# A change to a kernel

A Trainium2 kernel in Tile. Each change is traced through the code before it is run; then its result is given, and at the end why.

## The inputs

From the reference program:

~~~python
D_MODEL = 1024
BATCH = 1
SEQ = 256
DEPTH = 4
N_MIXERS = 3
BLOCK = 128
N_BUCKETS = 32
MAX_DISTANCE = 128
N_BIAS_CH = 16
DA_HEADS = 8
DA_QK_DIM = 64
DA_V_DIM = 2 * DA_QK_DIM
SB_HEADS = 16
SB_DIM = D_MODEL // SB_HEADS
SW_Q_HEADS = 16
SW_KV_HEADS = 4
SW_DIM = 64
SW_WINDOW = 128
D_FF = 2752
CONV_W = 3
EPS = 1e-6
NEG = -1e30
N_A = (DEPTH + 2) // 3
N_B = (DEPTH + 1) // 3
N_C = DEPTH // 3
DEPTH_2 = 1
D_MIX = D_MODEL
N_ATTN_HEADS = 8
ATTN_HEAD_DIM = 64
D_ATTN = N_ATTN_HEADS * ATTN_HEAD_DIM
D_POOL = D_MIX - D_ATTN
POOL_WINDOWS = (2, 4, 8, 16)
N_POOL_GROUPS = len(POOL_WINDOWS)
POOL_GROUP_DIM = D_POOL // N_POOL_GROUPS
D_IN = 3 * D_ATTN + D_POOL
MOBA_BLOCK = 256
MOBA_TOPK = 3
Q_CHUNK = 32
N_MEM = 256
XA_HEADS = 4
XA_HEAD_DIM = D_MODEL // XA_HEADS
D_FF_2 = 2816
MACARON_WEIGHT = 0.5
RMS_EPS = 1e-6
_drawn_inputs = setup_inputs
def setup_inputs(seed=0):
    out = dict(first_inputs(seed))
    for name, value in second_inputs(seed + 1).items():
        if name != "x":
            out[name + "_2"] = value
    return out
def setup_inputs(seed=0):
    import zlib
    import numpy as np
    out = dict(_drawn_inputs(seed))
    spreads = {}
    factors = {'sw_sinks': 4.658}
    for name, (base, spread) in spreads.items():
        noise = np.random.default_rng([zlib.crc32(name.encode()), seed]).standard_normal(out[name].shape)
        drawn = base * np.exp(spread * noise) if base else spread * noise
        out[name] = __import__('jax').numpy.asarray(drawn.astype(out[name].dtype))
    for name, factor in factors.items():
        out[name] = (out[name] * factor).astype(out[name].dtype)
    return out
~~~

## The kernel

This version passes the check below. Parts that the changes do not touch are left out, as marked.

~~~python
import math
from contextlib import ExitStack, contextmanager
import numpy as np
import concourse.bacc as bacc
import concourse.bass as bass
import concourse.tile as tile
from concourse import bass_utils, mybir
F32 = mybir.dt.float32
F32R = mybir.dt.float32r
AF = mybir.ActivationFunctionType
OP = mybir.AluOpType
AX = mybir.AxisListType
PSUM = bass.MemoryType.PSUM
DRAM = bass.MemoryType.DRAM
P = 128
T = 256
D = 1024
KT = 8
DEPTH = 4
D_FF = 2752
D_FF2 = 2816
NEG = -1e30
EPS = 1e-6
N_UNITS = 564
N_CHUNKS = N_UNITS // 2
PLAN = [
    dict(steps=(14, 15, 11, 0, 9, 0, 9, 2, 9, 2, 12), last=(18, 7, 9, 1, 4, 1, 7, 11, 5, 1, 6), q=(2, 6), k=(5, 2),
         q_hi="A", k_hi="V", k_lo="AA"),
    dict(steps=(14, 9, 3, 7, 4, 9, 2), last=(17, 8, 1, 8, 4, 9, 2), q=(2, 8), k=(2, 5), q_hi="A", k_hi="V", k_lo="AV"),
    dict(steps=(13, 8, 6, 4, 11, 8), last=(15, 8, 6, 0, 8, 2), q=(2, 8), k=(1, 8), q_hi="A", k_hi="A", k_lo="AA",
         norm="VVAV"),
    dict(steps=(14, 15, 11, 0, 9, 3, 9, 2, 9, 1, 12), last=(18, 7, 9, 1, 4, 0, 7, 11, 5, 1, 6), q=(2, 4), k=(6, 2),
         q_hi="A", k_hi="V", k_lo="AA"),
]
MIX_PLAN = dict(steps=(7, 13, 9, 7, 19, 1), last=(6, 17, 9, 10, 2, 7), norm="VVVV")
R_WAIT = (0, 4)
AHEAD = (3, 4, 4, 4)
XA_STEPS = (0, 13, 3, 6)
PACE = dict(mix=13, xa=8, ffn2=3)
NORM_AT = (24, 12, 16, 11)
V_AT = (6, 5, 4, 6)
POST_AT = (4, 3)
LAG = (9, 7, 8, 9)
WARM = 12
DIRECT_LAG = 7
GAINS = (
    ["attn_norm%d" % i for i in range(DEPTH)] + ["ffn_norm%d" % i for i in range(DEPTH)]
    + ["final_norm", "ffn1_pre_g_2", "ffn1_post_g_2", "mix_pre_g_2", "mix_post_g_2", "xa_pre_g_2",
       "mem_g_2", "xa_post_g_2", "ffn2_pre_g_2", "ffn2_post_g_2"]
)
GAIN_COL = {n: KT * i for i, n in enumerate(GAINS)}
SUBLN_COL = KT * len(GAINS)
PSCALE_COL = SUBLN_COL + 2
SINK_COL = PSCALE_COL + 4
CONV_COL = SINK_COL + 32
N_UP = 43
N_VEC = CONV_COL + DEPTH * 4 * N_UP
SW_HEADS = []
for _p in range(2):
    for _r in range(4):
        SW_HEADS.append((8 * _p + _r, 8 * _p + 4 + _r))
def up_cols(i):
    if i < 21:
        return [np.arange(128 * i, 128 * i + 128), np.arange(D_FF + 128 * i, D_FF + 128 * i + 128)]
    a = np.arange(128 * 21, D_FF)
    return [np.concatenate([a, D_FF + a])]
def t5_bucket(dist):
    d = np.maximum(dist, 0)
    large = 16 + (np.log(np.maximum(d, 1).astype(np.float32) / 16) / math.log(8.0) * 16).astype(np.int32)
    return np.where(d < 16, d, np.minimum(large, 31))
class Act:
    def __init__(self, hl, stacked=None):
        self.hl, self.h, self.l, self.done, self.stacked = hl, hl[:, 0], hl[:, 1], set(), stacked
class Net:
    def __init__(self, tc, ctx, A):
        self.tc = tc
        self.nc = tc.nc
        self.A = A
        self.side = []
        self.made = {}
        pool = lambda n, b, **k: ctx.enter_context(tc.tile_pool(name=n, bufs=b, **k))
        self.const = pool("const", 1)
        self.res = pool("res", 1)
        self.stage = pool("stage", 4)
        self.wsp = pool("wsp", 5)
        self.tmp = pool("tmp", 2)
        self.pu = pool("pu", 3, space=PSUM)
        self.psd = pool("psd", 5, space=PSUM)
        self.dram = pool("dram", 1, space=DRAM)
        self.rec = []
# ... lines 91 to 102 left out
    def dma_to(self, c):
        while self.n_dma <= min(c, N_CHUNKS - 1):
            i = self.n_dma
            t = self.stage.tile([P, 2048], F32, tag="stage", name="stage")
# ... lines 107 to 113 left out
            else:
                n = 2 if i == 1 else 1
                for q in range(n):
                    qs = slice(q * 2048 // n, (q + 1) * 2048 // n)
                    self.nc.sync.dma_start(out=t[:, qs], in_=self.A["w"][i, :, qs])
                    if i == 1 and q == 0:
                        self.nc.sync.dma_start(out=self.x[:, 6:8], in_=self.A["xT"][:, 6:8])
            self.chunks[i] = t
            self.n_dma += 1
    def split_to(self, u):
        while self.n_split <= min(u, N_UNITS - 1):
            self.dma_to(self.n_split // 2 + 3)
            gen = self.split_next(1024, self.lag)
            self.spawn(gen, next(gen))
    def split_next(self, step, lag=0):
        nc = self.nc
        i = self.n_split
        src = self.chunks[i // 2][:, (i % 2) * 1024:(i % 2) * 1024 + 1024]
        hi = self.wsp.tile([P, 1024], F32R, tag="whi", name="whi")
        lo = self.wsp.tile([P, 1024], F32R, tag="wlo", name="wlo")
        self.wunits[i] = (hi, lo)
        self.n_split += 1
        for o in range(0, 1024, step):
            s = slice(o, o + step)
            nc.scalar.activation(hi[:, s], src[:, s], AF.Copy)
            if lag:
                yield lag
            nc.vector.tensor_tensor(lo[:, s], src[:, s], hi[:, s].bitcast(F32), OP.subtract)
            yield 0
    def take(self, n=1):
        u, o = divmod(self.pos, 8)
        assert o + n <= 8
        if o <= 4 < o + n or o == 4:
            self.split_to(u + self.AHEAD)
            self.wunits.pop(u - 1, None)
        self.pos += n
        hi, lo = self.wunits[u]
        return hi[:, o * 128:(o + n) * 128], lo[:, o * 128:(o + n) * 128]
    def wblock(self, name, idx, rows, cols):
        self.rec.append((name, idx, rows, cols))
        return self.take(1)
    def mm(self, out, lhsT, rhs, start, stop):
        self.nc.tensor.matmul(out, lhsT, rhs, start=start, stop=stop, skip_group_check=True)
    def fm(self, specs, act, kts, first=True, last=True, rows=None, wide=False):
        ah, al = act.h, act.l
        for kt in kts:
            rw = rows[kt] if rows is not None else np.arange(128 * kt, 128 * kt + 128)
            while kt not in act.done:
                self.tick(act)
            for out, name, idx, cols, clear in specs:
                hi, lo = self.wblock(name, idx, rw, cols)
                start, stop = first and clear and kt == kts[0], last and kt == kts[-1]
                if wide:
                    if kt == act.stacked:
                        self.mm(out[:, 0], hi, ah[:, kt], start, False)
                        self.mm(out[:, 0], lo, al[:, kt], False, stop)
                    else:
                        self.mm(out, hi, act.hl[:, :, kt], start, False)
                        self.mm(out[:, 0], lo, ah[:, kt], False, stop)
                else:
                    self.mm(out, hi, ah[:, kt], start, False)
                    self.mm(out, hi, al[:, kt], False, False)
                    self.mm(out, lo, ah[:, kt], False, stop)
                self.tick()
    def tm(self, outs, name, idx, cols, act):
        ah, al = act.h, act.l
        n = len(cols) // 128
        shared = n == 2
        for kt in range(KT):
# ... lines 183 to 186 left out
            for t in range(2):
                ts = slice(128 * t, 128 * t + 128)
                self.mm(outs[t], ah[:, kt, ts], hi, kt == 0 and not (shared and t), False)
                self.mm(outs[t], al[:, kt, ts], hi, False, False)
                self.mm(outs[t], ah[:, kt, ts], lo, False, kt == KT - 1)
            self.tick()
    def spawn(self, gen, delay=0, act=None):
        self.side.append([self.pos + delay, gen, act])
    def tick(self, force=False):
        for item in list(self.side):
            if item in self.side and (force is True or item[0] <= self.pos or force and item[2] is force):
                try:
                    item[0] = self.pos + next(item[1])
                except StopIteration:
                    self.side.remove(item)
    def drain(self):
        while self.side:
            self.tick(True)
    def ubank(self):
        return self.pu.tile([P, 512], F32, tag="u", name="u")
    def sbank(self):
        return self.psd.tile([P, 512], F32, tag="s", name="s")
    def gain(self, name, j):
        c = GAIN_COL[name] + j
        return self.vec[:, c:c + 1]
    def pin(self):
        self.nc.scalar.preload_act_table_set("natural_log_exp_and_others")
    def zero(self, out):
        rows, n = out.shape[0], out.shape[-1]
        src = self.ones[P - rows:, 0:1].to_broadcast([rows, n])
        self.nc.scalar.activation(out, src, AF.Copy, scale=0.0)
    def exp_ln(self, out, in_, func, **kw):
        self.nc.scalar.activation(out, in_, func, **kw)
    def silu(self, out, in_):
        self.nc.scalar.activation(out, in_, AF.Silu)
    def new_act(self, tag="xt", pool=None):
        pool = pool or self.res
        return Act(pool.tile([P, 2, KT, T], F32R, tag=tag, name=tag))
    def scaled_split(self, act, j, src, gcol):
        nc = self.nc
        h, l = act.h, act.l
        act.done.add(j)
        nc.scalar.activation(h[:, j], src, AF.Copy, scale=gcol)
        nc.vector.scalar_tensor_tensor(l[:, j], src, gcol, h[:, j].bitcast(F32), op0=OP.mult, op1=OP.subtract)
    def sumsq(self, j, src, n=KT, scale=None, key="ss", late=False):
        nc = self.nc
        kw = {} if scale is None else {"scale": scale}
        if j == 0:
            self.acc[key] = self.tmp.tile([P, T], F32, tag="acc" + key, name="acc" + key, bufs=1)
            nc.scalar.activation(self.acc[key], src, AF.Square, **kw)
            return lambda: None
        sq = self.tmp.tile([P, T], F32, tag="sq", name="sq")
# ... lines 239 to 243 left out
        def add():
            nc.vector.tensor_tensor(self.acc[key], self.acc[key], sq, OP.add)
            self.summed[key] = j + 1
        return add
    def ones_sum(self, acc):
        ps = self.sbank()
        self.mm(ps[:, :T], self.ones, acc, True, self.late is None)
        if self.late is not None:
            self.mm(ps[:, :T], self.ones, self.late, False, True)
            self.late = None
        return ps[:, :T]
    def rsqrt_of(self, out, src, scale):
        nc = self.nc
        ln = self.tmp.tile([P, T], F32, tag="ln", name="ln", bufs=1)[:, 0:out.shape[-1]]
        self.exp_ln(ln, src, AF.Ln, scale=scale, bias=self.eps)
        self.exp_ln(out, ln, AF.Exp, scale=-0.5)
    def norm_r(self, key="ss"):
        r = self.tmp.tile([P, T], F32, tag="r", name="r")
        if key == "direct":
            self.rsqrt_of(r, self.total, 1.0 / D)
            return r
        assert self.summed.pop(key) == KT
        self.rsqrt_of(r, self.ones_sum(self.acc[key]), 1.0 / D)
        return r
    def start_norm(self, f=None, tok=False, delay=10, wait=0):
        self.r = self.rq = self.rtok = None
        def gen():
            while self.summed.get("ss") != KT:
                yield 1
            yield wait
            self.r = self.norm_r()
            if f is not None:
                self.rq = self.tmp.tile([P, T], F32, tag="rq", name="rq", bufs=1)
                self.nc.scalar.activation(self.rq, self.r, AF.Copy, scale=f)
            yield 8
            if tok:
                self.rtok = self.tok_r(self.r)
        self.spawn(gen(), delay)
    def start_direct(self):
        self.r = None
        def gen():
            while self.total is None:
                yield 1
            self.r = self.norm_r("direct")
        self.spawn(gen(), 8)
    def tok_r(self, r):
        ps = self.sbank()
        for t in range(2):
            self.nc.tensor.transpose(ps[:, 128 * t:128 * t + 128], r[:, 128 * t:128 * t + 128], self.ident)
        rt = self.tmp.tile([P, 2], F32, tag="rtok", name="rtok")
        self.nc.vector.tensor_copy(rt, ps[:, 0:T].rearrange("p (t c) -> p t c", t=2)[:, :, 0])
        return rt
    def feed(self, act, j, g, split=True):
        nc, src, gcol = self.nc, self.x[:, j], self.gain(g, j)
        nc.scalar.activation(act.h[:, j], src, AF.Copy, scale=gcol)
        add = self.sumsq(j, src)
        def low():
            nc.vector.scalar_tensor_tensor(act.l[:, j], src, gcol, act.h[:, j].bitcast(F32), op0=OP.mult,
                                           op1=OP.subtract)
            act.done.add(j)
            add()
            yield 0
        self.spawn(low(), 1, act)
    def out_proj(self, name, idx, act, rows, evac, order=tuple(range(KT))):
        cols = [np.arange(128 * c, 128 * c + 128) for c in range(KT)]
        banks = [self.ubank() for _ in range(3)]
        at = lambda c: banks[c // 2][:, (c % 2) * T:(c % 2) * T + T]
        def step(cs, i):
            self.fm([(at(c), name, idx, cols[c], c % 2 == 0) for c in cs], act, order[i:i + 1], i == 0, i == KT - 1,
                    rows=rows)
# ... lines 314 to 325 left out
    def residual_evac(self, act, g):
        def evac(c, ps):
            self.nc.vector.tensor_tensor(self.x[:, c], self.x[:, c], ps, OP.add)
            self.feed(act, c, g)
        return evac
    def copy(self, e, out, in_):
        if e == "A":
            self.nc.scalar.activation(out, in_, AF.Copy)
        else:
            self.nc.vector.tensor_copy(out, in_)
    def q_parts(self, pool, ps):
        q = self.scaled(pool, ps, self.rq, "q", 2)
        plan = self.plan
        qs = pool.tile([P, 2, T], F32R, tag="qs", name="qs")
        def gen():
            self.copy(plan["q_hi"], qs, q.unsqueeze(1).to_broadcast([P, 2, T]))
            yield plan["q"][1]
            for j in range(2):
                own, other = slice(64 * j, 64 * j + 64), slice(64 - 64 * j, 128 - 64 * j)
                nc = self.nc
                nc.vector.tensor_tensor(qs[other, j], q[own], qs[own, j].bitcast(F32), OP.subtract)
            self.made[id(qs)] = qs
        self.spawn(gen(), plan["q"][0])
        return qs
    def k_parts(self, pool, ps, tag="", bufs=2):
        k = self.scaled(pool, ps, self.r, "k", 2)
        plan = self.plan
        ks = pool.tile([P, 2, T], F32R, tag="ks" + tag, name="ks" + tag, bufs=bufs)
        kl = self.klow[self.n_klow % len(self.klow)]
        self.n_klow += 1
        def gen():
            self.copy(plan["k_hi"], ks, k.unsqueeze(1).to_broadcast([P, 2, T]))
            yield plan["k"][1]
            for j in range(2):
                own, other = slice(64 * j, 64 * j + 64), slice(64 - 64 * j, 128 - 64 * j)
                self.nc.vector.tensor_tensor(kl[own, j], k[own], ks[own, j].bitcast(F32), OP.subtract)
                self.copy(plan["k_lo"][j], ks[other, j], ks[own, j])
            self.made[id(ks)] = ks
        self.spawn(gen(), plan["k"][0])
        return ks, kl
    def parts_made(self, q, k):
        while id(q) not in self.made or id(k[0]) not in self.made:
            yield 1
    def head_product(self, out, j, q, queries, k, keys, keys_first=False):
        own = slice(64 * j, 64 * j + 64)
        if isinstance(k, tuple):
            ks, kl = k
            parts = [(q[:, j, queries], ks[:, j, keys]), (q[:, j, queries], kl[:, j, keys])]
        else:
            parts = [(q[own, queries], k[own, keys])]
        for n, (a, b) in enumerate(parts):
            if keys_first:
                a, b = b, a
            self.mm(out, a, b, n == 0, n == len(parts) - 1)
    def scores(self, pool, qT, kT, khalf, bt, init):
        nc = self.nc
        s = pool.tile([P, 2, 384], F32, tag="s", name="s")
        mx = pool.tile([P, 4], F32, tag="mx", name="mx")
# ... lines 384 to 394 left out
        nm = pool.tile([P, 4], F32, tag="nm", name="nm")
        sm = pool.tile([P, 4], F32, tag="sm", name="sm")
# ... lines 397 to 404 left out
    def transposed(self, pool, a, ps):
        for i, o in ((0, 0), (1, 128), (2, 256)):
            self.nc.tensor.transpose(ps[:, o:o + 128], a[:, o:o + 128], self.ident)
    def load_bias(self, pool, kind, chans):
        bt = pool.tile([P, 2, 256], F32, tag="bt", name="bt", bufs=self.bt_bufs)
        c0, c1 = chans
        if kind == "alibi":
            self.nc.sync.dma_start(out=bt, in_=self.A["alibi"][c0:c0 + 2].rearrange("h p c -> p h c"))
            return bt
        src = self.bt_d[kind]
        src = src[c0:c1 + 1:c1 - c0]
        self.nc.sync.dma_start(out=bt, in_=src.rearrange("h p c -> p h c"))
        return bt
    def da_head(self, pool, oT, h, slot, q, k, vget):
# ... lines 419 to 426 left out
        rs = pool.tile([P, 4], F32, tag="rs", name="rs")
        nc.vector.reciprocal(rs, sm)
        nc.vector.tensor_scalar(rs[:, 2:4], rs[:, 2:4], self.nlam[:, slot:slot + 1], None, op0=OP.mult)
        a = pool.tile([P, 384], F32, tag="a", name="a")
# ... lines 431 to 439 left out
        aT = pool.tile([P, 384], F32, tag="aT", name="aT")
# ... lines 441 to 449 left out
        sq = pool.tile([P, T], F32, tag="osq", name="osq")
# ... lines 451 to 455 left out
        ro = pool.tile([P, T], F32, tag="ro", name="ro")
        self.rsqrt_of(ro, ss, 1.0 / 128)
        yield steps[7]
        f = pool.tile([P, T], F32, tag="of", name="of")
# ... lines 460 to 465 left out
    def sb_block(self, pool, oT, b, q, k, vget):
        nc = self.nc
        steps = self.plan["last" if b == 7 else "steps"][1:]
        zm = pool.tile([P, 2, 384], F32, tag="s", name="zm")
        e = pool.tile([P, 2, 384], F32, tag="e", name="e")
        sp = pool.tile([P, 2, 384], F32, tag="sp", name="sp")
        sh = pool.tile([P, 2, 384], F32R, tag="sh", name="sh")
        sl = pool.tile([P, 2, 384], F32R, tag="sl", name="sl")
# ... lines 474 to 480 left out
        self.exp_ln(e, e, AF.Exp, scale=-1.0)
# ... lines 482 to 486 left out
        yield steps[2]
        nc.vector.tensor_tensor(sl, sp, sh.bitcast(F32), OP.subtract)
        yield steps[3]
        aT = pool.tile([P, 2, 384], F32, tag="aT2", name="aT2")
        c0 = self.sbank().rearrange("p (j q) -> p j q", j=2)
        c1 = self.sbank()[:, 0:256].rearrange("p (j q) -> p j q", j=2)
        for n, t in enumerate((sh, sl)):
            self.mm(c0, self.tri_r, t[:, :, 0:256], n == 0, False)
            self.mm(c0[:, :, 128:256], self.ones_r, t[:, :, 256:384], False, n == 1)
            self.mm(c1, self.tri_r, t[:, :, 256:384], n == 0, n == 1)
        nc.vector.tensor_tensor(aT[:, :, 0:256], zm[:, :, 0:256], c0, OP.subtract)
        nc.vector.tensor_tensor(aT[:, :, 256:384], zm[:, :, 256:384], c1, OP.subtract)
        self.exp_ln(aT, aT, AF.Exp)
        yield steps[4]
        while vget(b) is None:
            yield 1
        yield from self.pv_pair(oT, b, aT, vget(b), (0, 1), steps[5])
    def pv_pair(self, oT, b, aT, vv, heads, wait):
        v, vo = vv
        po = self.sbank()
        for t, qs, ks in ((0, slice(0, 256), slice(0, 256)), (1, slice(128, 256), slice(256, 384))):
            for j in range(2):
                vs = slice(vo + 64 * heads[j], vo + 64 * heads[j] + 64)
                self.mm(po[64 * j:64 * j + 64, qs], v[:, t, vs], aT[:, j, ks], t == 0, t == 1)
        nc = self.nc
        nc.scalar.activation(oT.h[:, b], po[:, 0:T], AF.Copy)
        yield wait
        nc.vector.tensor_tensor(oT.l[:, b], po[:, 0:T], oT.h[:, b].bitcast(F32), OP.subtract)
        oT.done.add(b)
    def sm_block(self, pool, oT, b, q, k, vget, sinks, nxt, last):
        nc = self.nc
        steps = self.plan["last" if last else "steps"][1:]
        bt = self.bts.pop(b)
        if sinks is not None:
            yield from self.parts_made(q, k)
        if sinks is None:
            init = lambda j: -3e38
        else:
            init = lambda j: sinks[:, 2 * j:2 * j + 1]
        s, nm, sm = self.scores(pool, q, k, None, bt, init)
        nxt(b)
        if sinks is not None:
            es = pool.tile([P, 4], F32, tag="es", name="es")
            nc.vector.tensor_tensor(es, sinks, nm, OP.add)
            self.exp_ln(es, es, AF.Exp)
        yield steps[0]
        if sinks is not None:
            nc.vector.tensor_tensor(sm, sm, es, OP.add)
        rs = pool.tile([P, 4], F32, tag="rs", name="rs")
        nc.vector.reciprocal(rs, sm)
        for j in range(2):
            for t in range(2):
                sl = slice(0, 128) if t == 0 else slice(128, 384)
                c = 2 * j + t
                if self.plan["norm"][c] == "A":
                    nc.scalar.activation(s[:, j, sl], s[:, j, sl], AF.Copy, scale=rs[:, c:c + 1])
                else:
                    nc.vector.tensor_scalar(s[:, j, sl], s[:, j, sl], rs[:, c:c + 1], None, op0=OP.mult)
        yield steps[1]
        aT = pool.tile([P, 2, 384], F32, tag="aT2", name="aT2")
        for j in range(2):
            ps = self.sbank()
            self.transposed(pool, s[:, j], ps)
            nc.scalar.activation(aT[:, j], ps[:, 0:384], AF.Copy)
            if j == 0:
                yield steps[2]
        yield steps[3]
        while vget(b) is None:
            yield 1
        yield from self.pv_pair(oT, b, aT, vget(b), (0, 1), steps[4])
    def scaled(self, pool, ps, r, tag, bufs=4):
        t = pool.tile([P, T], F32, tag=tag, name=tag, bufs=bufs)
        self.scaled_ins = self.nc.vector.tensor_tensor(t, ps, r, OP.mult).ins
        return t
    def v_unit(self, vs, i, pool, name, idx, c0, xt, bufs=2):
        bank = self.ubank()
        outs = [bank[:, 0:256], bank[:, 256:512]]
        self.tm(outs, name, idx, np.arange(c0, c0 + 256), xt)
        v = pool.tile([P, 2, 256], F32, tag="v", name="v", bufs=bufs)
        for t in range(2):
            self.nc.scalar.activation(v[:, t], outs[t], AF.Copy, scale=self.rtok[:, t:t + 1])
        def ready():
            vs[i] = v
            yield 0
        self.spawn(ready(), self.v_at)
    def wide_unit(self, bank, name, idx, cols, act, kts=tuple(range(KT)), rows=None):
        out = bank.rearrange("p (a t) -> p a t", a=2)
        self.fm([(out, name, idx, cols, True)], act, kts, rows=rows, wide=True)
        return out
    def unit(self, name, idx, cols, act, kts=tuple(range(KT)), rows=None):
        u = self.ubank()
        self.fm([(u[:, :T], name, idx, cols, True)], act, kts, rows=rows)
        return u[:, :T]
    def units(self, name, idx, cols, act, kts=tuple(range(KT)), rows=None):
        us = [self.ubank()[:, :T] for _ in cols]
        self.fm([(u, name, idx, c, True) for u, c in zip(us, cols)], act, kts, rows=rows)
        return us
    def attn_layer(self, layer, xt):
        nc = self.nc
        mixer, slot = layer % 3, layer // 3
        self.plan = PLAN[layer]
        self.v_at = V_AT[layer]
        self.lag = LAG[layer]
        self.AHEAD = AHEAD[layer]
        with ExitStack() as st:
            pool = st.enter_context(self.tc.tile_pool(name="attn%d" % layer, bufs=2))
            oT = self.new_act("o", st.enter_context(self.tc.tile_pool(name="attno%d" % layer, bufs=1)))
            name = ("da_w_qkv", "sb_w_qkv", "sw_w_qkv")[mixer]
            blk = lambda c: np.arange(c, c + 128)
            self.start_norm(0.125, True, NORM_AT[layer])
            if layer == 0:
                self.spawn(self.small_constants(), 30)
            vs = {}
            rows = None
            if mixer == 2:
                self.bts = {b: self.load_bias(pool, 1, SW_HEADS[b]) for b in range(2)}
                vget = lambda b: vs.get(0) and (vs[0], 128 * (b // 4))
                def nxt(b):
                    if b + 2 < 8:
                        self.bts[b + 2] = self.load_bias(pool, 1, SW_HEADS[b + 2])
                def block(b, ps):
                    q = self.q_parts(pool, ps)
                    sk = self.vec[:, SINK_COL + 4 * b:SINK_COL + 4 * b + 4]
                    plan = self.plan["last" if b == 7 else "steps"]
                    self.spawn(self.sm_block(pool, oT, b, q, kk[b // 4], vget, sk, nxt, b == 7), plan[0], oT)
                rows = [np.concatenate([np.arange(64 * h, 64 * h + 64) for h in SW_HEADS[b]]) for b in range(8)]
                k0, k1, q0 = self.units(name, slot, [blk(D), blk(D + 128), rows[0]], xt)
                kk = [self.k_parts(pool, k, str(i), 1) for i, k in enumerate((k0, k1))]
                block(0, q0)
                self.v_unit(vs, 0, pool, name, slot, D + 256, xt)
                for b in range(1, 8):
                    block(b, self.unit(name, slot, rows[b], xt))
            else:
                vget = lambda h: vs.get(h // 2) and (vs[h // 2], 128 * (h % 2))
                if layer == 0:
                    self.bts = {}
                    self.spawn(self.bias_tables(pool), 2)
                    banks = [self.ubank(), self.ubank()]
                    self.tm(banks, name, slot, np.arange(2 * D, 2 * D + 512), xt)
                    def first_v():
                        v = pool.tile([P, 2, 512], F32, tag="v0", name="v0", bufs=1)
                        for t in range(2):
                            nc.scalar.activation(v[:, t], banks[t], AF.Copy, scale=self.rtok[:, t:t + 1])
                        vs.update({i: v[:, :, 256 * i:256 * i + 256] for i in range(2)})
                        yield 0
                    self.spawn(first_v(), 11)
                elif mixer == 0:
                    self.bts = {h: self.load_bias(pool, 0, (2 * h, 2 * h + 1)) for h in range(2)}
                for h in range(8):
                    cols = [blk(128 * h), blk(D + 128 * h)]
                    if h == 0 and layer == 0:
                        b = self.ubank()
                        q, k = b[:, :T], b[:, T:]
                        self.fm([(q, name, slot, cols[0], True), (k, name, slot, cols[1], False)], xt, range(KT))
                        q, k = self.q_parts(pool, q), self.k_parts(pool, k)
                    elif h == 0:
                        q, k = self.units(name, slot, cols, xt)
                        q, k = self.q_parts(pool, q), self.k_parts(pool, k)
                    else:
                        q = self.q_parts(pool, self.unit(name, slot, cols[0], xt))
                        k = self.k_parts(pool, self.unit(name, slot, cols[1], xt))
                    head = self.da_head(pool, oT, h, slot, q, k, vget) if mixer == 0 else self.sb_block(
                        pool, oT, h, q, k, vget)
                    self.spawn(head, self.plan["last" if h == 7 else "steps"][0], oT)
                    if h // 2 not in vs and h in (0, 2, 4, 7):
                        self.v_unit(vs, h // 2, pool, name, slot, 2 * D + 128 * (h // 2 * 2), xt, 3)
            xf = self.new_act()
            self.out_proj("w_o", layer, oT, rows, self.residual_evac(xf, "ffn_norm%d" % layer))
        return xf
    def ffn_layer(self, layer, xf, nxt):
        nc = self.nc
        name = "ffn_w_up"
        cv = lambda i, part, tap: self.vec[:, CONV_COL + ((layer * 4 + tap) * N_UP + 2 * i + part):][:, 0:1]
        with ExitStack() as st:
            pool = st.enter_context(self.tc.tile_pool(name="ffn%d" % layer, bufs=2))
            gp = st.enter_context(self.tc.tile_pool(name="ffng%d" % layer, bufs=1))
            ga = Act(gp.tile([P, 2, 22, T], F32R, tag="ghl", name="ghl"), 21)
            gh, gl = ga.h, ga.l
            gz = gl[:, 21]
            self.zero(gz[64:])
            ub = [gp.tile([P, 2, 258], F32, tag="ub%d" % i, name="ub%d" % i) for i in range(3)]
            for t in ub:
                nc.gpsimd.memset(t[:, :, 0:2], 0.0)
            self.lag = 6
            self.AHEAD = 4
            self.start_norm(delay=27)
            order = [0, 21] + list(range(1, 21))
            lead = [up_cols(0), up_cols(21)]
            banks = [self.ubank(), self.ubank()]
            def gate(n, i, bank):
                np_ = len(up_cols(i))
                m = P if np_ == 2 else 64
                while self.r is None:
                    yield 1
                u = ub[n % 3]
                nc.vector.tensor_tensor(
                    u[:, 0:np_, 2:258], bank[:, 0:np_ * T].rearrange("p (a t) -> p a t", t=T),
                    self.r.unsqueeze(1).to_broadcast([P, np_, T]), OP.mult)
                yield 2
                y = pool.tile([P, 2, T], F32, tag="y", name="y")
                for p in range(np_):
                    nc.scalar.activation(y[:, p], u[:, p, 2:258], AF.Identity, scale=cv(i, p, 2), bias=cv(i, p, 3))
                def taps(p):
                    for tap in (1, 0):
                        nc.vector.scalar_tensor_tensor(y[:, p], u[:, p, tap:tap + T], cv(i, p, tap), y[:, p],
                                                       op0=OP.mult, op1=OP.add)
                yield 2
                taps(0)
                yield 1
                gs = pool.tile([P, T], F32, tag="gs", name="gs")
                self.silu(gs[:m], y[:m, 0])
                if np_ == 2:
                    taps(1)
                yield 4
                g = pool.tile([P, T], F32, tag="g", name="g")
                if np_ == 2:
                    nc.vector.tensor_tensor(g, gs, y[:, 1], OP.mult)
                else:
                    nc.scalar.activation(g[:64], y[64:128, 0], AF.Copy)
                    nc.vector.tensor_tensor(g[:64], gs[:64], g[:64], OP.mult)
                nc.scalar.activation(gh[:m, i], g[:m], AF.Copy)
                if np_ == 1:
                    nc.scalar.activation(gz[:64], g[:64], AF.Copy)
                if n == 21:
                    self.pin()
                yield 4
                low = gl[:, i] if np_ == 2 else gh[64:, i]
                nc.vector.tensor_tensor(low, g[:m], gh[:m, i].bitcast(F32), OP.subtract)
                ga.done.add(i)
            def start(n, i, bank, delay=0):
                gen = gate(n, i, bank)
                self.spawn(gen, delay or next(gen), ga)
            self.fm([(b[:, p * T:p * T + T], name, layer, cols, p == 0)
                     for b, parts in zip(banks, lead) for p, cols in enumerate(parts)], xf, range(KT))
            for n, i in enumerate(order):
                if n >= 2:
                    bank = self.ubank()
                    for p, cols in enumerate(up_cols(i)):
                        self.fm([(bank[:, p * T:p * T + T], name, layer, cols, True)], xf, range(KT))
                    start(n, i, bank)
                else:
                    start(n, i, banks[n], 8 * n)
            xn = self.new_act()
            rows = [np.arange(128 * kt, 128 * kt + 128) for kt in range(21)]
            rows.append(np.tile(np.arange(128 * 21, D_FF), 2))
            def after(c, ps):
                for n in range(2):
                    nc.vector.tensor_tensor(self.x[:, c], self.x[:, c], ps[:, n], OP.add)
                nxt(xn, c)
            self.down("ffn_w_down", layer, ga, order, after, rows)
            self.lag = 4
        return xn
    def down(self, name, idx, act, order, after, rows=None):
        cols = [np.arange(128 * c, 128 * c + 128) for c in range(KT)]
        outs = [self.ubank().rearrange("p (a t) -> p a t", a=2) for _ in range(2)]
        self.fm([(out, name, idx, c, True) for out, c in zip(outs, cols)], act, order, rows=rows, wide=True)
        for c in range(2):
            after(c, outs[c])
        for c in range(2, KT):
            after(c, self.wide_unit(self.ubank(), name, idx, cols[c], act, order, rows))
    def swiglu(self, tag, xt, rget, down):
        nc = self.nc
        with ExitStack() as st:
            pool = st.enter_context(self.tc.tile_pool(name=tag, bufs=2))
            gp = st.enter_context(self.tc.tile_pool(name=tag + "g", bufs=1))
            ga = Act(gp.tile([P, 2, 22, T], F32R, tag="ghl", name="ghl"))
            gh, gl = ga.h, ga.l
            self.lag = 6
            rget()
            names = ["%s_%s_2" % (tag, w) for w in ("w_gate", "w_up")]
            blk = lambda i: np.arange(128 * i, 128 * i + 128)
            pair = lambda: [b.rearrange("p (a t) -> p a t", a=2) for b in (self.ubank(), self.sbank())]
            def gate(i, outs):
                u = pool.tile([P, 2, T], F32, tag="u", name="u")
                for p in range(2):
                    nc.scalar.activation(u[:, p], outs[p][:, 1], AF.Copy)
                yield 1
                for p in range(2):
                    nc.vector.tensor_tensor(u[:, p], outs[p][:, 0], u[:, p], OP.add)
                while self.r is None:
                    yield 1
                nc.vector.tensor_tensor(u, u, self.r.unsqueeze(1).to_broadcast([P, 2, T]), OP.mult)
                yield 3
                gs = pool.tile([P, T], F32, tag="gs", name="gs")
                self.silu(gs, u[:, 0])
                yield 3
                g = pool.tile([P, T], F32, tag="g", name="g")
                nc.vector.tensor_tensor(g, gs, u[:, 1], OP.mult)
                nc.scalar.activation(gh[:, i], g, AF.Copy)
                if i == 21:
                    self.pin()
                yield 3
                nc.vector.tensor_tensor(gl[:, i], g, gh[:, i].bitcast(F32), OP.subtract)
                ga.done.add(i)
            lead = [pair(), pair()]
            self.fm([(lead[i][p], names[p], 0, blk(i), True) for i in range(2) for p in range(2)], xt, range(KT),
                    wide=True)
            for i in range(22):
                if i < 2:
                    self.spawn(gate(i, lead[i]), 7 * i, ga)
                else:
                    outs = pair()
                    for p in range(2):
                        self.fm([(outs[p], names[p], 0, blk(i), True)], xt, range(KT), wide=True)
                    gen = gate(i, outs)
                    self.spawn(gen, next(gen), ga)
            down(ga)
            self.lag = 4
    def wide_evac(self, evac):
        def after(c, ps):
            t = self.tmp.tile([P, T], F32, tag="ln", name="ln", bufs=1)
            self.nc.scalar.activation(t, ps[:, 1], AF.Copy)
            self.nc.vector.tensor_tensor(t, ps[:, 0], t, OP.add)
            evac(c, t)
        return after
    def post_evac(self, gcol, late=False):
        def after(c, ps):
            add = self.sumsq(c, ps, key="post", late=late)
            self.nc.scalar.activation(self.f[:, c], ps, AF.Copy, scale=gcol(c))
            add()
        return after
    def post_apply(self, act, g, pace, direct=False):
        nc = self.nc
        if direct:
            total = self.sbank()[:, 0:T]
            warm = self.sbank()
        r = self.norm_r("post")
        if direct:
            for _ in range(WARM):
                self.mm(warm[:, 0:P], self.ones_r, self.ones_r, True, True)
        yield 2
        def apply(c):
            nc.vector.tensor_tensor(self.f[:, c], self.f[:, c], r, OP.mult)
            nc.vector.tensor_tensor(self.x[:, c], self.x[:, c], self.f[:, c], OP.add)
        apply(0)
        for c in range(KT):
            if direct:
                self.direct_feed(act, c, g, total)
            if c + 1 < KT:
                apply(c + 1)
            if not direct:
                self.feed(act, c, g)
            yield pace
    def direct_feed(self, act, c, g, total):
        nc = self.nc
        self.scaled_split(act, c, self.x[:, c], self.gain(g, c))
        sq = self.tmp.tile([P, T], F32, tag="sq", name="sq")
        nc.scalar.activation(sq, self.x[:, c], AF.Square)
        def add():
            self.mm(total, self.ones, sq, c == 0, c == KT - 1)
            if c == KT - 1:
                self.total = total
            yield 0
        self.spawn(add(), DIRECT_LAG)
    def token_major(self, act):
        while len(act.done) < KT:
            yield 1
        yield 100
        self.xk = self.f.rearrange("p c t -> p (c t)").rearrange("p (t d) -> p t d", t=2)
        for t in range(2):
            for h in range(2):
                ps = self.sbank()
                for c in range(4):
                    self.nc.tensor.transpose(ps[:, 128 * c:128 * c + 128],
                                             self.x[:, 4 * h + c, 128 * t:128 * t + 128], self.ident)
                self.nc.scalar.activation(self.xk[:, t, 512 * h:512 * h + 512], ps, AF.Copy)
                yield 30
    def finish(self, act, out):
        nc = self.nc
        y = self.x.rearrange("p c t -> p (c t)").rearrange("p (t d) -> p t d", t=2)
        ss = self.fp.tile([P, 2, 2], F32, tag="fss", name="fss")
        st = self.fp.tile([P, 2], F32, tag="fst", name="fst")
        ah, al = act.h, act.l
        name = "ffn2_w_down_2"
        def product(bank, t, kt, parts):
            hi, lo = parts
            ts = slice(128 * t, 128 * t + 128)
            self.mm(bank, ah[:, kt, ts], hi, kt == 0, False)
            self.mm(bank, al[:, kt, ts], hi, False, False)
            self.mm(bank, ah[:, kt, ts], lo, False, kt == 21)
        def evac(bank, t, h):
            sq = self.fp.tile([P, 512], F32, tag="fsq", name="fsq")
            nc.scalar.activation(sq, bank, AF.Square, accum_out=ss[:, t, h:h + 1])
            if h == 1:
                r = st[:, t:t + 1]
                nc.vector.tensor_tensor(r, ss[:, t, 0:1], ss[:, t, 1:2], OP.add)
                self.rsqrt_of(r, r, 1.0 / D)
            cs = slice(512 * h, 512 * h + 512)
            nc.vector.scalar_tensor_tensor(y[:, t, cs], bank, 0.5, self.grow[:, cs], op0=OP.mult, op1=OP.mult)
        def last(t):
            r = st[:, t:t + 1]
            a, x = y[:, t], self.xk[:, t]
            nc.scalar.activation(a[:, 0:256], a[:, 0:256], AF.Copy, scale=r)
            nc.gpsimd.tensor_tensor(a[:, 0:256], a[:, 0:256], x[:, 0:256], OP.add)
            for c0, c1 in ((256, 640), (640, 1024)):
                nc.vector.scalar_tensor_tensor(a[:, c0:c1], a[:, c0:c1], r, x[:, c0:c1], op0=OP.mult, op1=OP.add)
                nc.sync.dma_start(out=out[t, :, c0:c1], in_=a[:, c0:c1])
            (nc.scalar if t else nc.sync).dma_start(out=out[t, :, 0:256], in_=a[:, 0:256])
        for h in range(2):
            banks = [self.ubank() for _ in range(2)]
            held = []
            for kt in range(22):
                for i in range(4):
                    c = 512 * h + 128 * i
                    self.rec.append((name, 0, np.arange(128 * kt, 128 * kt + 128), np.arange(c, c + 128)))
                parts = self.take(4)
                while kt not in act.done:
                    self.tick(act)
                if h == 0 or kt < 18:
                    for t in range(2):
                        product(banks[t], t, kt, parts)
                    self.tick()
                else:
                    held.append((kt, parts))
            for t in range(2):
                for kt, parts in held:
                    product(banks[t], t, kt, parts)
                evac(banks[t], t, h)
                if h == 1:
                    last(t)
# ... lines 907 to 911 left out
                    def rmem():
                        self.rmem = self.norm_r("mem")
                        yield 6
                        self.rmtok = self.tok_r(self.rmem)
# ... lines 916 to 926 left out
    def pool_group(self, pool, oT, g, ps):
        nc = self.nc
        p = pool.tile([P, 272], F32, tag="pp", name="pp")
        nc.gpsimd.memset(p[:, 0:16], 0.0)
        nc.vector.tensor_tensor(p[:, 16:272], ps, self.r, OP.mult)
        ic = pool.tile([P, T], F32, tag="ic", name="ic", bufs=1)
# ... lines 933 to 935 left out
        for i in range(g + 1):
            sh = 1 << i
            dst = pool.tile([P, 272], F32, tag="ps%d" % (i % 2), name="ps%d" % (i % 2), bufs=1)
# ... lines 939 to 941 left out
        d = pool.tile([P, T], F32, tag="pd", name="pd", bufs=1)
# ... lines 943 to 955 left out
        def nxt(b):
            if b + 2 < 4:
                self.bts[b + 2] = self.load_bias(pool, "alibi", (2 * b + 4, 2 * b + 5))
# ... lines 959 to 973 left out
    def xa_head(self, pool, oT, h, q):
# ... lines 975 to 980 left out
        mx = pool.tile([P, 4], F32, tag="mx", name="mx")
        sm = pool.tile([P, 4], F32, tag="sm", name="sm")
        rs = pool.tile([P, 4], F32, tag="rs", name="rs")
        s = pool.tile([P, 2, 256], F32, tag="s", name="s")
# ... lines 985 to 994 left out
        for kt in range(2):
# ... lines 996 to 998 left out
        aT = pool.tile([P, 2, 256], F32, tag="aT2", name="aT2")
# ... lines 1000 to 1012 left out
    def xa(self, xt, pool, oT):
        blk = lambda n: np.arange(128 * n, 128 * n + 128)
        for h in range(4):
            ps = self.units("xa_wq_2", 0, [blk(2 * h), blk(2 * h + 1)], xt)
            q = [self.scaled(pool, p, self.rq, "q", 5) for p in ps]
            self.spawn(self.xa_head(pool, oT, h, q), XA_STEPS[0], oT)
    def prelude(self, small):
        nc, A, c = self.nc, self.A, self.const
        tile_ = lambda n, s, d=F32: c.tile(s, d, name=n)
        self.x = self.res.tile([P, KT, T], F32, name="x")
        self.vec = tile_("vec", [P, N_VEC])
        self.oh = small.tile([32, 400], F32, name="oh")
        self.mk = small.tile([16, 2, 384], F32, name="mk")
        self.rv = small.tile([16, 2, 384], F32, name="rv")
        self.lamt = small.tile([64, 4, 2], F32, name="lamt")
        self.lprod = small.tile([64, 4], F32, name="lprod")
        self.tri = small.tile([P, P], F32, name="tri")
# ... lines 1030 to 1067 left out
    def bias_rows(self, pb):
        nc = self.nc
        self.rows_d = self.dram.tile([2, 16, 384], F32, name="rows_d")
        self.bt_d = self.dram.tile([2, 16, P, 256], F32, name="bt_d")
        nc.vector.tensor_tensor(self.rv[:, 0], pb[:16, 0:384], self.mk[:, 0], OP.add)
        nc.sync.dma_start(out=self.rows_d[0], in_=self.rv[:, 0])
        self.dma_to(3)
        self.toeplitz(0, 0, 4)
    def bias_tables(self, pool):
        self.bts[0] = self.load_bias(pool, 0, (0, 1))
        yield 16
        self.bts[1] = self.load_bias(pool, 0, (2, 3))
        self.toeplitz(0, 4, 8)
        yield 24
        self.toeplitz(0, 8, 16)
    def window_rows(self):
        self.nc.vector.tensor_tensor(self.rv[:, 1], self.rv[:, 0], self.mk[:, 1], OP.add)
        self.nc.sync.dma_start(out=self.rows_d[1], in_=self.rv[:, 1])
        self.toeplitz(1, 0, 16)
    def toeplitz(self, n, c0, c1):
        first = self.rows_d[n, c0]
        src = bass.AP(tensor=first.tensor, offset=first.offset + 127, ap=[[384, c1 - c0], [-1, P], [1, 256]])
        self.nc.sync.dma_start(out=self.bt_d[n, c0:c1], in_=src)
    def small_constants(self):
# ... lines 1092 to 1097 left out
        ls = self.tmp.tile([P, 4], F32, tag="ls", name="ls", bufs=1)
# ... lines 1099 to 1121 left out
    def final_feed(self, act, j):
        x = self.x[:, j]
        self.scaled_split(act, j, x, self.gfin[:, j:j + 1])
        self.sumsq(j, x)()
        self.sumsq(j, x, scale=self.gain("final_norm", j), key="fin")()
    def start_final(self):
        self.r = None
        self.spawn(self.final_r(), 10)
    def final_r(self):
# ... lines 1131 to 1133 left out
        t = self.tmp.tile([P, T], F32, tag="fin", name="fin", bufs=1)
        nc.vector.tensor_tensor(t, ss, r, OP.mult)
        nc.vector.tensor_tensor(t, t, r, OP.mult)
        rr = self.tmp.tile([P, T], F32, tag="rr", name="rr", bufs=1)
# ... lines 1138 to 1144 left out
    def run(self, out):
        with self.tc.manual_schedule(), ExitStack() as low:
            pool = low.enter_context(self.tc.tile_pool(name="low", bufs=1))
            self.klow = [pool.tile([P, 2, T], F32R, name="klow%d" % i) for i in range(2)]
            self.n_klow = 0
            with self.tc.tile_pool(name="small", bufs=1) as small:
                xt = self.prelude(small)
                xf = self.attn_layer(0, xt)
            self.body(xf, out, low)
    def body(self, xf, out, low):
        nc = self.nc
        def nxt_of(layer):
            if layer + 1 < DEPTH:
                return lambda act, c: self.feed(act, c, "attn_norm%d" % (layer + 1))
            return self.final_feed
        xt = self.ffn_layer(0, xf, nxt_of(0))
        for layer in range(1, DEPTH):
# ... lines 1162 to 1164 left out
        with ExitStack() as st:
            b2 = st.enter_context(self.tc.tile_pool(name="b2", bufs=1))
            self.f = b2.tile([P, KT, T], F32, name="f")
            mp = st.enter_context(self.tc.tile_pool(name="mt", bufs=1))
            self.mt = self.new_act("mt", mp)
            def load_mem():
                ms = {}
                for j in range(KT + 1):
                    if j < KT:
                        ms[j] = mp.tile([P, T], F32, tag="mem", name="mem", bufs=2)
                        nc.gpsimd.dma_start(out=ms[j], in_=self.A["memT"][:, j])
                    yield 12
                    if j:
                        m = ms.pop(j - 1)
                        self.scaled_split(self.mt, j - 1, m, self.gain("mem_g_2", j - 1))
                        self.sumsq(j - 1, m, key="mem")()
                    yield 4
# ... lines 1182 to 1185 left out
            with ExitStack() as s2:
                kv = s2.enter_context(self.tc.tile_pool(name="kv", bufs=1))
                self.mK = kv.tile([P, KT, T], F32, name="mK")
                self.mV = kv.tile([P, 2, D], F32, name="mV")
                xm = self.new_act()
                self.spawn(self.post_apply(xm, "mix_pre_g_2", PACE["mix"]), POST_AT[0], xm)
                self.start_norm(0.125, True, wait=R_WAIT[0])
                self.mem_units(0, 8)
                oT = self.new_act("o", kv)
                with self.tc.tile_pool(name="mix", bufs=2) as pool:
# ... lines 1196 to 1203 left out
                with self.tc.tile_pool(name="xa", bufs=2) as pool:
# ... lines 1205 to 1209 left out
            self.fp = st.enter_context(self.tc.tile_pool(name="fin", bufs=1))
            self.grow = self.fp.tile([P, D], F32, name="grow")
# ... lines 1212 to 1237 left out
def feature_major(a):
    return np.ascontiguousarray(a.reshape(T, KT, P).transpose(2, 1, 0))
def kernel(**inputs):
# ... lines 1241 to 1256 left out
    for layer in range(DEPTH):
# ... lines 1258 to 1269 left out
    A = {}
    for n, a in arrays.items():
        A[n] = nc.dram_tensor(n, a.shape, F32, kind="ExternalInput").ap()
    A["w"] = nc.dram_tensor("w", (N_CHUNKS, P, 2048), F32, kind="ExternalInput").ap()
    out = nc.dram_tensor("out", (2, P, D), F32, kind="ExternalOutput").ap()
# ... lines 1275 to 1278 left out
    for n, (name, idx, rows, cols) in enumerate(net.rec):
# ... lines 1280 to 1288 left out
~~~

## The check

Each version is built for the chip and then run in the instruction-level simulator with its race detector on. The run must end, and the outputs must be finite and agree with the reference within bounds. A version can fail by a data race, a semaphore race, a deadlock, NaN or inf, wrong values, a read of memory that it has not written, or a refusal by the build. The simulator fills memory that was never written with NaN and refuses most reads of bytes that still belong to an earlier tile. Tile gives a tile its slot at its first write; tiles of one tag take their slots in the order in which the code first writes them, while other ready work may be reordered; a deadlock over slots is found when the kernel is built.

## Change 1, to the kernel above

~~~diff
--- before.py
+++ after.py
@@ -42,6 +42,7 @@
 POST_AT = (4, 3)
 LAG = (9, 7, 8, 9)
 WARM = 12
+SWITCH = 5
 DIRECT_LAG = 7
 GAINS = (
     ["attn_norm%d" % i for i in range(DEPTH)] + ["ffn_norm%d" % i for i in range(DEPTH)]
@@ -672,16 +673,21 @@
             self.start_norm(delay=27)
             order = [0, 21] + list(range(1, 21))
             lead = [up_cols(0), up_cols(21)]
-            banks = [self.ubank(), self.ubank()]
-            def gate(n, i, bank):
+            bank = lambda p: (self.sbank() if p else self.ubank()).rearrange("p (a t) -> p a t", a=2)
+            def gate(n, i, outs, normed):
                 np_ = len(up_cols(i))
                 m = P if np_ == 2 else 64
-                while self.r is None:
-                    yield 1
                 u = ub[n % 3]
-                nc.vector.tensor_tensor(
-                    u[:, 0:np_, 2:258], bank[:, 0:np_ * T].rearrange("p (a t) -> p a t", t=T),
-                    self.r.unsqueeze(1).to_broadcast([P, np_, T]), OP.mult)
+                for p, o in enumerate(outs):
+                    nc.scalar.activation(u[:, p, 2:258], o[:, 1], AF.Copy)
+                yield 1
+                for p, o in enumerate(outs):
+                    nc.vector.tensor_tensor(u[:, p, 2:258], o[:, 0], u[:, p, 2:258], OP.add)
+                if not normed:
+                    while self.r is None:
+                        yield 1
+                    nc.vector.tensor_tensor(u[:, 0:np_, 2:258], u[:, 0:np_, 2:258],
+                                            self.r.unsqueeze(1).to_broadcast([P, np_, T]), OP.mult)
                 yield 2
                 y = pool.tile([P, 2, T], F32, tag="y", name="y")
                 for p in range(np_):
@@ -713,19 +719,35 @@
                 low = gl[:, i] if np_ == 2 else gh[64:, i]
                 nc.vector.tensor_tensor(low, g[:m], gh[:m, i].bitcast(F32), OP.subtract)
                 ga.done.add(i)
-            def start(n, i, bank, delay=0):
-                gen = gate(n, i, bank)
+            def start(n, i, outs, delay=0, normed=False):
+                gen = gate(n, i, outs, normed)
                 self.spawn(gen, delay or next(gen), ga)
-            self.fm([(b[:, p * T:p * T + T], name, layer, cols, p == 0)
-                     for b, parts in zip(banks, lead) for p, cols in enumerate(parts)], xf, range(KT))
+            def normed_input(kt):
+                xr, g = self.tmp.tile([P, T], F32, tag="rq", name="rq", bufs=1), self.gain("ffn_norm%d" % layer, kt)
+                nc.vector.tensor_tensor(xr, self.x[:, kt], self.r, OP.mult)
+                yield 0
+                nc.scalar.activation(xf.h[:, kt], xr, AF.Copy, scale=g)
+                yield 1
+                nc.vector.scalar_tensor_tensor(xf.l[:, kt], xr, g, xf.h[:, kt].bitcast(F32), op0=OP.mult,
+                                               op1=OP.subtract)
+                xf.done.add(kt)
+                yield 0
+            first = [[bank(p) for p in range(len(parts))] for parts in lead]
+            self.fm([(o, name, layer, cols, True) for outs, parts in zip(first, lead) for o, cols in zip(outs, parts)],
+                    xf, range(KT), wide=True)
             for n, i in enumerate(order):
                 if n >= 2:
-                    bank = self.ubank()
-                    for p, cols in enumerate(up_cols(i)):
-                        self.fm([(bank[:, p * T:p * T + T], name, layer, cols, True)], xf, range(KT))
-                    start(n, i, bank)
+                    outs = [bank(p) for p in range(2)]
+                    normed = n > SWITCH
+                    for p, (o, cols) in enumerate(zip(outs, up_cols(i))):
+                        for kt in range(KT):
+                            self.fm([(o, name, layer, cols, True)], xf, [kt], kt == 0, kt == KT - 1, wide=True)
+                            if n == SWITCH and p == 1:
+                                xf.done.discard(kt)
+                                self.spawn(normed_input(kt), 0, xf)
+                    start(n, i, outs, normed=normed)
                 else:
-                    start(n, i, banks[n], 8 * n)
+                    start(n, i, first[n], 8 * n)
             xn = self.new_act()
             rows = [np.arange(128 * kt, 128 * kt + 128) for kt in range(21)]
             rows.append(np.tile(np.arange(128 * 21, D_FF), 2))
~~~

### Trace

1. The hunks, in order.
 - `SWITCH = 5`: a new module constant.
 - `gate`: takes `outs` and `normed`. PSUM banks now have shape [P, 2, 256]: part 0 from `ubank` (tag "u", 3 slots), part 1 from `sbank` (tag "s", 5 slots). The write of `ub[n % 3]` becomes an ACT copy, a DVE add, and, if not normed, a DVE multiply by `self.r`.
 - `start`: passes `normed` along.
 - `normed_input(kt)`: new generator. It touches `self.tmp` tag "rq" with `bufs=1`, `self.x[:, kt]`, `self.r`, `xf.h[:, kt]`, `xf.l[:, kt]` and `xf.done`.
 - `first`: three banks for the lead units 0 and 21, multiplied wide.
 - The unit loop: one `fm` call per `kt`, wide; at n = 5, p = 1 each `kt` is discarded from `xf.done` and a generator is spawned.

2. Do the wide products compute the same sum? `fm` with `wide=True` issues `out += hi * hl[:, :, kt]` and `out[:, 0] += lo * ah`. `xf.stacked` is None, so the stacked branch is never taken. Plane 0 holds hi·h + lo·h and plane 1 holds hi·l. `gate` copies plane 1 and adds plane 0, which restores the three terms. A wide output has 512 fp32 columns, which is one bank, as the Trainium skill's PSUM page allows.

3. Start flags: the per-`kt` call passes `kt == 0` as `first` and `kt == KT - 1` as `last`. `start` is true only at kt = 0 on the whole-bank matmul; each part owns its bank, so no other group's written-bits are cleared. In the lead, all three specs use `clear=True`, each on its own bank. This closes.

4. Weight order: the lead visits kt, then the three column sets, as before. Later units visit p, then kt, as before. `take` is called 24 times for the lead and 16 per later unit, the old counts, so the chunk count holds.

5. PSUM slots: u tiles are n = 0, 1, 2, then n = 3 reuses the slot of n = 0. Gate 0 copies at once (`delay or next(gen)` with delay 0) and adds one block later, ahead of n = 3 by about 16 blocks. Gate 1 begins at +8 and has added by about +10, before n = 4. The s tiles have five slots and a similar lifetime. `down` takes two u banks; their former users, n = 19 and 20, have added by then. The banks are now freed before the wait on `self.r`, which removes one dependence.

6. `ub[n % 3]`: is it overwritten while a gate waits for r? `start_norm(delay=27)` yields r near block 28 or 29. Gate 0 writes ub[0] near 24 and reads it last near 34. Gate 3 writes ub[0] at 24 + 32 = 56. Each later gate needs about 6 blocks against a reuse distance of 48. The memset columns 0:2 are not touched. This closes.

7. Unit 21 (n = 1) has one part: `u[:, 0]` is written, and the multiply covers `0:1`. `y[:, 0]` is the only part read afterwards. Operands are legal: ACT and DVE read PSUM, at most one PSUM input per DVE instruction.

8. Is `self.r` set for `normed_input`? The first spawn is at block 24 + 48 + 8 + 1 = 81, well past r. `self.x` changes only in `after`, during `down`. The gain column is the one the feed used, so x·r·g is the normalised input, and n > 5 skips the multiply by r. The n = 5 gate still multiplies. The in-place rewrite of `xf.h[:, kt]` follows the last unnormalised read of that `kt`, because the spawn stands after the `fm` of p = 1. Tile tracks that write-after-read.

9. Now the "rq" slot. Each generator runs three steps: DVE writes `xr`; ACT reads it into `xf.h`; DVE reads it into `xf.l`. The yields are 0 and 1. Let the position after `take` for kt = 0 be p.
 - After that `fm`, G0 is spawned with time p.
 - kt = 1: position p+1; the tick runs G0 step one: DVE writes xr0, time p+1. G1 is then spawned, time p+1.
 - kt = 2: position p+2; the tick runs G0 step two (ACT writes `h[:, 0]`, then `yield 1`, time p+3), then G1 step one: DVE writes xr1.
 - kt = 3: position p+3; the tick runs G0 step three: DVE reads xr0 for `l[:, 0]`.
 So the code places the write of xr1 before the last read of xr0.

10. Can the slot bear this? `self.tmp.tile([P, T], F32, tag="rq", name="rq", bufs=1)` has one slot. xr1 takes its slot at its first write, which must wait until xr0 is released, and that waits for all accessors of xr0, the `scalar_tensor_tensor` into `xf.l[:, 0]` included. That reader is on DVE, as is the write of xr1, and stands behind it in the code.

11. Could another engine's progress save it? The passing code's `sq` in `direct_feed` has 2 slots, with pace 3 and lag 7, so a third `sq` can precede the first one's reader. There the writer is ACT and the reader PE, so PE reaches the reader while ACT waits. Here both instructions sit in one engine's stream: the write waits for an instruction after it in that stream.

12. Could the scheduler move the reader forward? `run` opens `self.tc.manual_schedule()`, under which the printed timing of every generator appears meant to be kept. If ready work may still pass the blocked write, `l[:, 0]` is ready (xr0 and `h[:, 0]` exist, and the matmuls of kt = 0 are issued), and the cycle vanishes. The name and the careful pacing point to the written order. The Trainium skill gives the VectorE queue as strict FIFO, so the hardware adds no reordering.

13. Do forced ticks alter the interleave? At n = 5, p = 1, kt + 1 is still in `xf.done`, so `while kt not in act.done` does not spin there. Trips 2 through 7 repeat step 9's pattern. At n = 6, G7 may be forced, which is later than the first conflict.

14. Weighing: products, banks, `ub` and weights close. The single "rq" slot has two lives overlapping on one engine from the second spawned `kt`, in every FFN layer, layer 0 first. With code order kept, DVE waits on its own later instruction, which the build should find as a deadlock. The doubt left is whether manual scheduling lets the ready reader go first; if it does, nothing else traced fails. The forecast is a deadlock over the "rq" slot.

Verdict before the run: it deadlocks (chance of passing: 24 in 100).

### Result

The version deadlocked.

~~~text
DeadlockException: Deadlock detected!
Tile rq_2105 (needed by I-2106, InstTensorTensor from kernel.py::727) is waiting for a slot of tag 'rq' (without tag= or offset=, a tile's tag is its name) of pool 'tmp' (bufs=1); all of that tag's slots are held by rq_2100.
Tile stage_2198 (needed by I-2199, InstDMACopy from kernel.py::119) is waiting for a slot of tag 'stage' (without tag= or offset=, a tile's tag is its name) of pool 'stage' (bufs=4); all of that tag's slots are held by stage_1905, stage_1980, stage_2042, stage_2113.
If the tiles on a line above must be live at the same time, raise bufs= for their tag or give some of them another tag.
  line 1297, in kernel: with tile.TileContext(nc) as tc, ExitStack() as ctx:
~~~

## Trying a fix

Steps 9 and 10 found it: `rq_2105` is xr1, the holder `rq_2100` is xr0, `bufs=1`. The `stage_2198` line likely follows from the blocked stream. The repair must finish each reader before the next `xr`; dropping `yield 0` does so without another slot.

~~~diff
--- before.py
+++ after.py
@@ -726,5 +726,4 @@
                 xr, g = self.tmp.tile([P, T], F32, tag="rq", name="rq", bufs=1), self.gain("ffn_norm%d" % layer, kt)
                 nc.vector.tensor_tensor(xr, self.x[:, kt], self.r, OP.mult)
-                yield 0
                 nc.scalar.activation(xf.h[:, kt], xr, AF.Copy, scale=g)
                 yield 1
~~~

G0 now writes xr0 and `h[:, 0]` at p+1; `yield 1` makes it due at p+2. That tick visits G0 before G1, so xr0's last read precedes xr1's write. Later pairs repeat this, and a forced tick keeps list order. No space is added. `xf.h` is still rewritten only after its matmuls are issued. The remaining risk is a second fault hidden behind this deadlock, most likely in PSUM slots; step 5's lifetimes make that unlikely. Chance of passing: 87 in 100.

The patched version passed the check.

The run confirms that the build now ends and the check passes; the patched version was not run on a chip. The patch cures the fault and keeps the whole change, giving up only the step between an `xr` multiply and its copy. "The repair must finish each reader before the next `xr`" is too strong: two slots would do, since the third write at p+3 stands behind G0's read.

## Why change 1 failed

A tile's first write waits until its slot is released, and release waits for every access to the earlier tile, so no such access may stand behind the waiting write in the same engine's order. That a tile gets its slot at its first write is stated with the check; the order comes from the code, and that no ready work freed the slot comes from the message. Before the change, the printed lines used this tag only for `self.rq`, made once in a `start_norm` that asks for it.

On a chip. The build stops while the instructions are being ordered, so no program exists and nothing reaches a chip.

The trace in hindsight. The forecast was right, by the real cause: steps 9 and 10 decided it. Step 13 is false in "G7 may be forced": G7 is spawned at p+7, runs at p+8 and p+9, and marks its `kt` done at p+10, while n = 6 first tests kt = 7 at p+14, so no force is needed. Step 12 left open whether ready work may pass the blocked write; the message settles that the reader did not free the slot. Step 11's `direct_feed` pace partly rests on left-out lines.

To carry over. When staggered generators each make a tile of one tag, lay out by position the first write of each new tile and the last access to the tile whose slot it takes. Where the written order is kept, the build blocks if that access stands behind the write in the same engine's stream, or waits for work that does; with `bufs=1` the tile in question is the one just before.
